# A change to a kernel

A Trainium2 kernel in raw Bass. Each change is traced through the code before it is run; then its result is given, and at the end why.

## The inputs

From the reference program:

~~~python
D_MODEL = 1024
BATCH = 1
SEQ = 256
DEPTH = 2
GRID_W = 64
CTX_LEN = 256
HEAD_DIM = 64
ATTN_WIDTH = D_MODEL // 2
N_Q_HEADS = ATTN_WIDTH // HEAD_DIM
N_KV_HEADS = N_Q_HEADS // 4
GQA_GROUP = N_Q_HEADS // N_KV_HEADS
KV_WIDTH = N_KV_HEADS * HEAD_DIM
POOL_WINDOWS = (2, 4, 8, 16)
N_POOL_GROUPS = len(POOL_WINDOWS)
POOL_WIDTH = D_MODEL // 4
POOL_GROUP = POOL_WIDTH // N_POOL_GROUPS
N_FOURIER_GROUPS = 4
FOURIER_WIDTH = D_MODEL // 4
FOURIER_GROUP = FOURIER_WIDTH // N_FOURIER_GROUPS
MIX_WIDTH = ATTN_WIDTH + POOL_WIDTH + FOURIER_WIDTH
Q_END = ATTN_WIDTH
K_END = Q_END + KV_WIDTH
KV_END = K_END + KV_WIDTH
POOL_END = KV_END + POOL_WIDTH
IN_WIDTH = POOL_END + FOURIER_WIDTH
D_FF = -(-8 * D_MODEL // (3 * 256)) * 256
Q_BLOCK = 128
ROPE_THETA = 10000.0
EPS = 1e-6
CONV_WIDTH = 512
CONV_K = 31
N_HEADS = 8
QK_DIM = 64
V_DIM = 2 * QK_DIM
ATTN_WIDTH_2 = N_HEADS * V_DIM
QK_COLS = N_HEADS * 2 * QK_DIM
D_FF_2 = 4 * D_MODEL
ROPE_BASE = 10000.0
CONV_OFF = 0
def setup_inputs(seed=0):
    out = dict(first_inputs(seed))
    for name, value in second_inputs(seed + 1).items():
        if name != "x":
            out[name + "_2"] = value
    return out
def setup_inputs(seed=0):
    import zlib
    import numpy as np
    out = dict(_drawn_inputs(seed))
    spreads = {}
    factors = {'b_ada': 2.813,
     'g_mix': 5.12,
     'g_ffn': 3.017,
     'q_gain': 8.0,
     'k_gain': 8.0,
     'pool_scale': 7.207,
     'norm1_g_2': 8.0,
     'b_gate_2': 64.0,
     'q_norm_g_2': 28.929,
     'k_norm_g_2': 25.067,
     'lam_q_2': 3.752,
     'lam_k_2': 3.771,
     'attn_norm_g_2': 64.0,
     'b_dw_2': 64.0,
     'conv_ln_g_2': 64.0,
     'conv_ln_b_2': 64.0,
     'norm2_g_2': 6.733}
    for name, (base, spread) in spreads.items():
        noise = np.random.default_rng([zlib.crc32(name.encode()), seed]).standard_normal(out[name].shape)
        drawn = base * np.exp(spread * noise) if base else spread * noise
        out[name] = __import__('jax').numpy.asarray(drawn.astype(out[name].dtype))
    for name, factor in factors.items():
        out[name] = (out[name] * factor).astype(out[name].dtype)
    return out
~~~

## The kernel

This version passes the check below. Parts that the changes do not touch are left out, as marked.

~~~python
from contextlib import ExitStack
import numpy as np
import concourse.bass as bass
from concourse import mybir
P = 128
F32 = mybir.dt.float32
F32R = mybir.dt.float32r
ALU = mybir.AluOpType
ACT = mybir.ActivationFunctionType
AX_X = mybir.AxisListType.X
D = 1024
KD = D // P
NX = 256
NT = 512
HD = 64
# ... lines 16 to 22 left out
PPAD = 8
# ... lines 24 to 27 left out
ADA_BANKS = 3
# ... lines 29 to 31 left out
    by_k = False
    def __init__(self, kind=None, i=None, number=None, layer=None, src=None, k0=None, nk=None, n=None, role=None, m=None,
                 gain=None, func=None, dst=None, dst_free=None, other=None, free=None, gate=None, wk0=None, tile=None,
                 k=None, ready=None, mat=None, q=None, slot=None, slot_free=None, norm_done=None, block=None, item=None,
                 bank=None, half=None, which=None, stream=None, what=None, idx=None, h=None, j=None, glu=None, ev=None,
                 first=None, qslot=None, kslot=None, vslot=None, c0=None, keys=None, steps=None, units=None,
                 blocks=None, place=None, total=None, psum=None, sq=None, r=None, made=None,
                 ox=None, todo=None):
        self.kind, self.i, self.number, self.layer, self.src, self.k0 = kind, i, number, layer, src, k0
        self.nk, self.n, self.role, self.m, self.gain, self.func = nk, n, role, m, gain, func
        self.dst, self.dst_free, self.other, self.free, self.gate, self.wk0 = dst, dst_free, other, free, gate, wk0
        self.tile, self.k, self.ready, self.mat, self.q, self.slot = tile, k, ready, mat, q, slot
        self.slot_free, self.norm_done, self.block, self.item, self.bank, self.half = slot_free, norm_done, block, item, bank, half
        self.which, self.stream, self.what, self.idx, self.h, self.j = which, stream, what, idx, h, j
        self.glu, self.ev, self.first, self.qslot, self.kslot, self.vslot = glu, ev, first, qslot, kslot, vslot
        self.c0, self.keys, self.steps, self.units, self.blocks, self.place = c0, keys, steps, units, blocks, place
        self.todo = todo
        self.total, self.psum, self.sq, self.r, self.made, self.ox = total, psum, sq, r, made, ox
# ... lines 50 to 52 left out
    for layer in range(LAYERS):
        first = layer < 2
# ... lines 55 to 64 left out
def plan():
# ... lines 66 to 68 left out
    last = {}
    used = {}
    def signal(name, n=1):
        c[name] = c.get(name, 0) + n
        return name, c[name]
# ... lines 74 to 77 left out
        before = last.get((resource, slot))
        last[resource, slot] = release
        return slot, before
    def use_aux(s):
        s.aux_value = signal("aux_read")[1]
        s.aux_free = ("aux_read", s.aux_value - 1)
        s.rd = after("aux_read")
    def step(kind, **kw):
        s = Step(kind=kind, i=counts.get(kind, 0), **kw)
        counts[kind] = s.i + 1
        steps.append(s)
        return s
# ... lines 90 to 105 left out
        s.mix = signal("mix_ready", n)
    def qk_block(layer, mat, m, n, gain, sq="sq"):
        s = wb(layer, mat, m, "act", 0, KD, n, "q", gain=gain, sq=sq)
        s.sq_free = last.get((sq, 0))
        s.qg, s.qg_free = take("qg", 2, None)
        return s
    def rstd(k, n, ready, mat="ones", sq="sq", q=None):
        s = step("rstd", k=k, n=n, ready=ready, mat=mat, sq=sq, q=q)
        use_aux(s)
        s.y_free = last.get(("y", 0))
        s.ms_free = after("rstd_done")
        if q:
            s.block = q.layer // 2
            s.turned = signal("turn_ready")
            s.pt, s.pt_free = take("pt", 2 if s.block == 0 else 1, signal("turn_read"))
        return s
    def newton(r):
        s = step("newton", r=r, n=r.n)
        r.done = signal("rstd_done")
        last[r.sq, 0] = r.done
        return r
# ... lines 127 to 147 left out
    def turn_probs(item):
        s = step("T", item=item)
        s.pt = []
        for h in range(2 if item.first else 1):
            ev = signal("pt_read")
            pt, free = take("pt", 2 if item.first else 1, ev)
# ... lines 154 to 156 left out
        item.pt = s.pt
# ... lines 158 to 188 left out
    before = None
# ... lines 190 to 194 left out
        before = None
# ... lines 196 to 198 left out
        s.pt, s.pt_free = take("pt", 2 if made.layer < 2 else 1, s.ev)
        last[src, 0] = s.ev
        return s
    def ada(layer, bank, half, k, psum="sc"):
        s = step("ada", layer=layer, bank=bank, half=half, k=k, psum=psum)
        s.used = signal("ada_used")
        raw.append(("ada", s))
        if (half, k) == (0, 0):
            s.sc_free = last.get(("sc", 0)) if psum == "sc" else last.get(("pt", 1))
        if (half, k) == (1, KD - 1):
            s.mods = signal("mods_read")
            last[("sc", 0) if psum == "sc" else ("pt", 1)] = s.mods
            signal("mods_ready")
        return s
    def ada_list(layer, banks=range(ADA_BANKS)):
        return [(layer, b, h, k) for b in banks for h in range(2) for k in range(KD)]
# ... lines 215 to 223 left out
    def norm(layer, which, n, fill=(), r=None):
        r = r or newton(rstd(D, n, after("square_added")))
        for f in fill:
            f()
        s = step("nx", layer=layer, which=which, n=n, norm_done=r.done)
        s.act_free = ("wb_done", len(blocks))
        s.x0 = c.get("xn_ready", 0)
        signal("xn_ready", KD)
        s.h0 = c.get("xh_ready", 0)
        signal("xh_ready", KD)
        s.a0 = c.get("act_ready", 0)
        signal("act_ready", KD)
        last["y", 0] = after("act_ready")
        s.mods = ("mods_ready", layer * ADA_BANKS + (1 if which == 1 else 3))
        return s
    def resid(layer, mat, m, k0, nk, n, gate, squares=False, **kw):
# ... lines 240 to 251 left out
    def ffn(layer, n, fill, next_n):
        first = layer < 2
        todo = []
        groups = hidden_groups(layer)
        state = {}
# ... lines 257 to 279 left out
        def down(g, m):
            def go():
                k0 = groups[g][0]
# ... lines 283 to 300 left out
        spread(todo[2:], [lambda a=a: ada(*a) for a in fill])
    def q_items(first, qslot, kslot, vslot, tile, context, ready):
        out = []
        for stream in range(2 if context else 1):
            for qt in range(2):
                c0 = stream * NX + qt * P
                keys = (NX, NT) if stream else (0, NT)
# ... lines 308 to 317 stand in the diff
        held = {}
        def block(name, *args):
            def go():
                held[name] = qk_block(layer, *args) if name[0] in "kq" else w(*args[:-1], **args[-1])
# ... lines 322 to 326 left out
        def finish(name, dst, slot):
# ... lines 328 to 353 left out
        made = {}
# ... lines 355 to 399 left out
        for t in range(4):
            its = q_items(True, t % 2, 0, 0, t, both, (held["k", "done"], held["q%d" % t, "done"], held["vt"]))
            rest = work[t * per:(t + 1) * per]
            if t < 3:
                name = "q%d" % (t + 1)
                q = [block(name, "w_q", t + 1, n, "qg"), turn_norm(name), finish(name, "qT", (t + 1) % 2)]
# ... lines 406 to 408 left out
        last["kT", 0] = after("scores_done")
        last["v", 0] = after("pv_done")
        for m in range(KD):
# ... lines 412 to 421 stand in the diff
        tap_value = [0] * 4
        def conv_taps(count):
            todo = []
            for _ in range(count):
# ... lines 426 to 429 left out
                tap_value[t] = signal("tap_done")[1]
                todo.append((t, taps_done[t], before_it))
                taps_done[t] += 1
            if todo:
                step("tap", todo=todo, n=n, layer=layer, glu=[g.rel for g in glu])
        for t in range(4):
            g = w("w_cg", t, n, "sg", func=ACT.Sigmoid)
            g.qg, g.qg_free = take("sgl", 2, None)
            a = w("w_ca", t, n, "glu", other=g, free=last.get(("cz", 0)))
            if t == 0:
                together(g, a)
            last["sgl", g.qg] = a.rel
# ... lines 442 to 457 stand in the diff
            s.h0 = c.get("ln_h", 0)
# ... lines 459 to 472 stand in the diff
                held["k", h] = qk_block(layer, "w_k", h, NT, "kg", sq="sqo")
            def v_block():
                held["v", h] = w("w_v", h, NT, "v", dst="vf", dst_free=last.get(("vf", 0)))
            def q_block():
                held["q", h] = qk_block(layer, "w_q", h, n, "qg")
            def k_norm():
                held["k", h] = qk_norm(held["k", h])
            def q_norm():
# ... lines 481 to 485 left out
            def q_done():
                held["qr", h] = qk_finish(held["q", h], "qT", h % 2, last.get(("qT", h % 2)))
            return [q_block, k_block, q_norm, q_done, v_block, k_norm, k_done, v_turn]
        def out_norm(h):
            def square():
                s = step("osq", n=n, slot=h % 2)
                s.ready = held["o", h]
                s.sq_free = last.get(("sq", 0))
                s.done = signal("o_squared")
                held["os", h] = s.done
            def total():
                held["or", h] = rstd(P, n, held["os", h])
            def scale():
                r = newton(held["or", h])
                s = step("ox", n=n, h=h, norm_done=r.done, layer=layer, slot=h % 2)
                s.x = signal("ox_ready")
                s.hi = signal("ox_hi")
                last["y", 0] = s.x
                s.mix_free = None if h < 4 else ("wb_done", state["yconv_end"])
                held["ox", h] = s
            def low():
                s = step("oxlo", ox=held["ox", h])
                finish_mix(s)
                last["o", h % 2] = s.mix
# ... lines 510 to 516 stand in the diff
        for f in head_work(0):
# ... lines 518 to 525 stand in the diff
                it.oslot = h % 2
            def mark(h=h):
                held["o", h - 1] = after("o_ready")
            q_block, k_block, q_norm, q_done, v_block, k_norm, k_done, v_turn = head_work(h + 1) if h < 7 else [lambda: None] * 8
            square, total, scale, low = out_norm(h - 1) if h else [lambda: None] * 4
            mark = mark if h else lambda: None
            if both:
                groups = [[q_block], [], [mark, q_norm, q_done, k_block], [square], [k_norm, k_done, v_block],
                          [total, v_turn], [scale], [low]]
# ... lines 535 to 550 stand in the diff
            attend(its, [lambda g=g: [f() for f in g] for g in groups])
            last["kT", h % 2] = after("scores_done")
# ... lines 553 to 562 stand in the diff
        s.h0 = c.get("xh_ready", 0)
        signal("xh_ready", KD)
        s.a0 = c.get("act_ready", 0)
        signal("act_ready", KD)
        last["cz", 0] = after("act_ready")
        for m in range(KD):
# ... lines 569 to 575 stand in the diff
        norm_square(m, NT, None)
    r = rstd(D, NT, after("square_added"))
    for a in ada_list(0, [0])[8:]:
        ada(*a)
    newton(r)
# ... lines 581 to 589 stand in the diff
    stream, w_at = [], 0
    marks = {id(x): entry for entry in raw for x in [entry[1]]}
    extra = [e for e in raw if e[0] == "ctx2"]
    seen_wb = [s for s in steps if s.kind == "wb"]
    def split_upto(n):
        nonlocal w_at
        while w_at < min(n, len(blocks)):
            stream.append(("w", w_at))
# ... lines 598 to 621 left out
PLAN = plan()
def build(nc, xin, ctx2, vec, cvec, lamv, wsmall, const, stream, out):
# ... lines 624 to 626 left out
    with ExitStack() as ctx:
# ... lines 628 to 635 left out
        mix_lo = sb("mix_lo", [P, KD, NT], F32R)
# ... lines 637 to 649 left out
        stage = sb("stage", [P, 5248])
# ... lines 651 to 654 left out
        qg = sb("qg", [P, 2, NT])
        sq = sb("sq", [P, NT])
        ms = sb("ms", [P, NT])
        rs = sb("rs", [P, NT])
# ... lines 659 to 669 left out
        aux = bank("aux")
# ... lines 671 to 674 left out
        ident, ones, heads = part(P), part(P), part(P)
        swap = [part(P), part(P)]
        rope_c, rope_s = [part(NX), None], [part(NX), None]
        rope_c[1], rope_s[1] = part(NX), part(NX)
        dft = part(2 * 2 * NX).rearrange("p (j n) -> p j n", j=2)
        chan_c, chan_s = part(HD), part(HD)
        inv = part(2 * NX).rearrange("p (i t) -> p i t", i=2)
# ... lines 682 to 687 stand in the diff
        p_out = stage[:, 1088:2112].rearrange("p (i n) -> p i n", i=2)
        f_in = stage[:, 2112:2624]
        f_tok = stage[:, 2624:3136].rearrange("p (t n) -> p t n", t=4)
        f_dft = stage[:, 3136:4160].rearrange("p (c n) -> p c n", c=2)
        p_sum = [stage[:, 4160:4704].rearrange("p (s n) -> p s n", s=2),
                 stage[:, 4704:5248].rearrange("p (s n) -> p s n", s=2)]
# ... lines 694 to 699 stand in the diff
            a = VEC[layer, name][0] + j
            return vecs[:, a:a + n]
        names = """wb_done out_act out_dve hi_ready lo_ready ada_used mods_read mods_ready square_done square_added
            aux_ready aux_read guess_ready rstd_done xn_ready xh_ready act_ready qk_ready windows_done pt_ready pt_read
            scores_done max_ready score_exp p_ready pv_done mix_ready lin_hi hid_hi relu_done tap_done o_ready
            o_squared ox_ready ox_hi ln_sum ln_sq ln_x ln_h s_done ln_done vec_in cond_in x_in const_in ctx2_in small_in stored
            silu_ready turn_ready turn_read dve_seq act_seq pool_seq bank_zero lam_ready sum_exp""".split()
        S = {n: ctx.enter_context(nc.semaphore(n)) for n in names}
        landed = [ctx.enter_context(nc.semaphore(f"landed{j}")) for j in range(RAW)]
        block = ctx.enter_context(nc.Block())
        def wait(eng, what):
            if what is not None and what[1] > 0:
                eng.wait_ge(S[what[0]], what[1])
# ... lines 713 to 718 left out
        def _(sp):
# ... lines 720 to 724 left out
            for kind, what in plan_.units:
                if kind == "ctx2":
                    wait(sp, what)
                    sp.dma_start(x[:, :, NX:NT], ctx2).then_inc(S["ctx2_in"], 16)
# ... lines 729 to 751 left out
        def _(pe):
# ... lines 753 to 757 left out
            for s in steps:
                if s.kind == "lam":
                    pe.wait_ge(S["const_in"], 16)
                    pe.wait_ge(S["lam_ready"], 1)
                    nc.tensor.matmul(pvb[:, 0:4], ones[0:HD, :], lam_prod[:, :], start=True, stop=True).then_inc(S["lam_ready"], 1)
                elif s.kind == "ada":
# ... lines 764 to 771 left out
                    for q in range(4):
                        ins = nc.tensor.matmul(ada_bank[32 * q:32 * q + 2, s.half * NX:(s.half + 1) * NX],
                                               cv[:, s.layer // 2, s.k, :], u[:, q], start=(s.k == 0), stop=(s.k == KD - 1))
                    ins.then_inc(S["ada_used"], 1)
                elif s.kind == "wb" and (s.mate is None or s.number < s.mate.number):
# ... lines 777 to 783 left out
                    for k in range(s.nk):
# ... lines 785 to 787 left out
                        for g in group:
                            assert g.n <= s.n and g.nk == s.nk
                            ps = outb[g.out][:, 0:g.n]
                            wl = w_lo[:, g.number % HL, k * P:(k + 1) * P]
                            wh = w_hi[:, g.number % HL, k * P:(k + 1) * P]
                            nc.tensor.matmul(ps, wl, xh, start=(k == 0), stop=False)
                            nc.tensor.matmul(ps, wh, xl, start=False, stop=False)
                            ins = nc.tensor.matmul(ps, wh, xh, start=False, stop=(k == s.nk - 1))
                            if k == s.nk - 1:
                                ins.then_inc(S["wb_done"], 1)
                elif s.kind == "rstd":
# ... lines 799 to 805 stand in the diff
                        nc.tensor.matmul(ptb[s.pt][:, 0:NX], swap[s.block], qg[:, s.q.qg, 0:NX], start=True, stop=True)\
                            .then_inc(S["turn_ready"], 1)
                elif s.kind == "tt":
                    src = vf if s.src == "vf" else f_in
                    wait(pe, s.ready)
                    wait(pe, s.pt_free)
                    for t in range(s.n // P):
                        ins = nc.tensor.transpose(ptb[s.pt][:, t * P:(t + 1) * P], src[:, t * P:(t + 1) * P], ident)
                    ins.then_inc(S["pt_ready"], 1)
                elif s.kind == "dft":
                    wait(pe, s.ready)
                    wait(pe, s.aux_free)
                    for j in range(2):
                        ins = nc.tensor.matmul(aux[:, :], f_tok[:, 2 * s.stream + j, :], dft[:, j, :], start=(j == 0), stop=(j == 1))
                    ins.then_inc(S["aux_ready"], 1)
                elif s.kind == "dfc":
                    wait(pe, s.ready)
                    wait(pe, s.aux_free)
                    for g in range(2):
                        rows = slice(HD * g, HD * g + HD)
                        nc.tensor.matmul(aux[rows, 0:s.n], chan_c[rows, :], f_dft[rows, 0, 0:s.n], start=True, stop=False)
                        ins = nc.tensor.matmul(aux[rows, 0:s.n], chan_s[rows, :], f_dft[rows, 1, 0:s.n], start=False, stop=True)
                    ins.then_inc(S["aux_ready"], 1)
                elif s.kind == "lin":
# ... lines 830 to 835 left out
                    for g in range(2):
                        rows = slice(HD * g, HD * g + HD)
                        ins = nc.tensor.matmul(aux[rows, 0:s.n], small[rows, w_at, :], src[rows], start=True, stop=True)
                    ins.then_inc(S["aux_ready"], 1)
                elif s.kind == "S":
# ... lines 841 to 845 left out
                    for h in range(2):
                        rows = slice(HD * h, HD * h + HD)
                        ins = nc.tensor.matmul(scb[h][:, 0:b - a], q_t[rows, it.qslot, it.c0:it.c0 + P],
                                               k_t[rows, it.kslot, a:b], start=True, stop=True)
                    ins.then_inc(S["scores_done"], 1)
                elif s.kind == "T":
# ... lines 852 to 854 left out
                    for h, t in enumerate(s.pt):
                        wait(pe, t.free)
                        for k in range((b - a) // P):
                            ins = nc.tensor.transpose(ptb[t.bank][:, k * P:(k + 1) * P], e_t[:, 2 * it.e + h, k * P:(k + 1) * P], ident)
                        ins.then_inc(S["pt_ready"], 1)
                elif s.kind == "PV":
                    it = s.item
                    a, b = it.keys
                    nk = (b - a) // P
                    wait(pe, it.ready[2])
                    wait(pe, s.pv_free)
                    for h, t in enumerate(it.pt):
                        wait(pe, t.ev)
                        rows = slice(HD * h, HD * h + HD) if it.first else slice(0, P)
                        for k in range(nk):
                            ins = nc.tensor.matmul(pvb[rows, 0:P], v_t[:, it.vslot, a // P + k, rows], p_t[:, t.slot, k, :],
                                                   start=(k == 0), stop=(k == nk - 1))
                    ins.then_inc(S["pv_done"], 1)
# ... lines 873 to 879 stand in the diff
            tables = [None]
            def exp_tables():
                if tables[0] != "exp":
                    nc.scalar.preload_act_table_set("natural_log_exp_and_others")
                    tables[0] = "exp"
            def link(ins):
                chain[0] += 1
                ins.then_inc(S["act_seq"], 1)
# ... lines 888 to 906 left out
            for s in steps:
# ... lines 908 to 913 left out
                elif s.kind == "wb":
                    split_hi(s.number + AHEAD)
                    hidden_hi()
                    ps = outb[s.out][:, 0:s.n]
                    if s.role == "q":
# ... lines 919 to 925 stand in the diff
                        act.wait_ge(S["wb_done"], s.number + 1)
                        dst = vf if s.dst == "vf" else f_in
                        nc.scalar.copy(dst[:, 0:s.n], ps).then_inc(S["out_act"], 1)
                    elif s.role == "pool":
                        wait(act, s.dst_free)
                        act.wait_ge(S["wb_done"], s.number + 1)
                        nc.scalar.copy(p_in[:, s.m, 0:s.n // NX, PPAD:PPAD + NX],
                                       ps.rearrange("p (s n) -> p s n", n=NX)).then_inc(S["out_act"], 1)
                    elif s.role == "sg":
                        wait(act, s.qg_free)
                        act.wait_ge(S["wb_done"], s.number + 1)
                        tables[0] = None
                        nc.scalar.activation(e_t[:, s.qg, 0:s.n], ps, s.func).then_inc(S["out_act"], 1)
                    elif s.role == "sig":
                        wait(act, s.qg_free)
# ... lines 941 to 946 left out
                    elif s.role == "sqr":
                        wait(act, s.sg_free)
                        act.wait_ge(S["wb_done"], s.number + 1)
                        nc.scalar.activation(e_t[:, s.sg, 0:s.n], ps, ACT.Relu).then_inc(S["relu_done"], 1)
                        held.append(s)
                elif s.kind == "nacc":
# ... lines 953 to 958 left out
                    if s.m:
                        wait(act, s.qg_free)
                        nc.scalar.activation(qg[:, s.qg, 0:s.n], x[:, s.m, 0:s.n], ACT.Square).then_inc(S["square_done"], 1)
                    else:
                        wait(act, s.sq_free)
                        nc.scalar.activation(sq[:, 0:s.n], x[:, s.m, 0:s.n], ACT.Square).then_inc(S["square_done"], 1)
                elif s.kind == "rstd":
# ... lines 966 to 968 left out
                    act.wait_ge(S["aux_ready"], s.aux_value)
                    ln = nc.scalar.activation(rs[:, 0:s.n], aux[:, 0:s.n], ACT.Ln, scale=1.0 / s.k, bias=eps[:, 0:1])
                    ln.then_inc(S["ln_done"], 1)
                    nc.scalar.activation(ms[:, 0:s.n], aux[:, 0:s.n], ACT.Identity, scale=1.0 / s.k, bias=eps[:, 0:1])\
# ... lines 973 to 979 stand in the diff
                    c1 = 0 if s.which == 1 else 24
                    for m in range(KD):
                        act.wait_ge(S["xn_ready"], s.x0 + m + 1)
                        t = e_t[:, m % 2, :]
                        for h in halves(s.n):
                            cols = slice(h * NX, (h + 1) * NX)
                            ins = nc.scalar.activation(t[:, cols], t[:, cols], ACT.Identity,
                                                       scale=mods[:, s.layer, c1 + 8 + m, h:h + 1],
# ... lines 988 to 992 left out
                elif s.kind == "tt":
                    dst = v_t[:, s.slot[1], :, :] if s.slot[0] == "v" else f_tok
# ... lines 995 to 997 left out
                    nc.scalar.copy(dst[:, 0:nt, :], ptb[s.pt][:, 0:s.n].rearrange("p (t n) -> p t n", n=P)).then_inc(S["pt_read"], 1)
                elif s.kind == "lin":
                    act.wait_ge(S["aux_read"], s.aux_value)
                    nc.scalar.copy(mix_hi[:, s.tile, 0:s.n], vf[:, 0:s.n]).then_inc(S["lin_hi"], 1)
                elif s.kind == "E":
# ... lines 1003 to 1007 left out
                    for h in range(2):
                        ins = nc.scalar.activation(e_t[:, 2 * it.e + h, 0:n], scb[h][:, 0:n], ACT.Exp, scale=HD ** -0.5,
                                                   bias=smax[:, it.e, h:h + 1], accum_out=ssum[:, it.e, h:h + 1])
                    ins.then_inc(S["score_exp"], 1)
# ... lines 1012 to 1019 left out
                elif s.kind == "O" and s.item.first:
# ... lines 1021 to 1023 left out
                elif s.kind == "osq":
                    wait(act, s.ready)
                    wait(act, s.sq_free)
                    nc.scalar.activation(sq[:, 0:s.n], o_rows[s.slot][:, 0:s.n], ACT.Square).then_inc(S["o_squared"], 1)
                elif s.kind == "ox":
# ... lines 1029 to 1044 stand in the diff
                elif s.kind == "merge":
                    wait(act, s.s_done)
                    wait(act, s.act_free)
                    for m in range(KD):
                        nc.scalar.copy(act_hi[:, m, 0:s.n], merged[:, m, 0:s.n]).then_inc(S["xh_ready"], 1)
        @block.gpsimd
        def _(pool):
            chain = [0]
            def link(ins):
                chain[0] += 1
                ins.then_inc(S["pool_seq"], 1)
                pool.wait_ge(S["pool_seq"], chain[0])
            for s in steps:
# ... lines 1058 to 1062 left out
                for i in range(2):
# ... lines 1064 to 1071 left out
                    for g, t in enumerate((top, bottom)):
                        rows = slice(HD * g, HD * g + HD)
                        for h in range(ns):
                            dst = p_out[rows, i, h * NX:(h + 1) * NX]
                            link(nc.gpsimd.tensor_tensor(dst, t[rows, h, PPAD:PPAD + NX], inv[rows, i, :], ALU.mult))
                            ins = nc.gpsimd.tensor_tensor(dst, dst, u[rows, h, PPAD:PPAD + NX], ALU.subtract)
                            if (i, g, h) == (1, 1, ns - 1):
                                ins.then_inc(S["windows_done"], 1)
# ... lines 1080 to 1082 left out
        def _(dve):
            chain = [0]
            held = []
            def link(ins):
                chain[0] += 1
                ins.then_inc(S["dve_seq"], 1)
# ... lines 1089 to 1110 left out
            for s in steps:
# ... lines 1112 to 1135 left out
                elif s.kind == "wb":
                    ps = outb[s.out][:, 0:s.n]
# ... lines 1138 to 1148 left out
                    elif s.role == "sqr":
                        dve.wait_ge(S["relu_done"], s.relu[1])
                        wait(dve, s.hf_free)
                        nc.vector.tensor_tensor(e_t[:, 2 + s.hf, 0:s.n], e_t[:, s.sg, 0:s.n], ps, ALU.mult).then_inc(S["out_dve"], 1)
# ... lines 1153 to 1155 left out
                    elif s.role == "glu":
# ... lines 1157 to 1161 left out
                        nc.vector.tensor_tensor(z_pad[:, s.m, 0:s.n // NX, PAD:PAD + NX],
                                                e_t[:, s.other.qg, 0:s.n].rearrange("p (s n) -> p s n", n=NX),
                                                ps.rearrange("p (s n) -> p s n", n=NX), ALU.mult).then_inc(S["out_dve"], 1)
                    elif s.role == "resid":
                        wait(dve, s.mods)
                        dve.wait_ge(S["wb_done"], s.number + 1)
                        for h in halves(s.n):
                            cols = slice(h * NX, (h + 1) * NX)
                            ins = nc.vector.scalar_tensor_tensor(
                                out=x[:, s.m, cols], in0=ps[:, cols], scalar=mods[:, s.layer, s.gate + s.m, h:h + 1],
                                in1=x[:, s.m, cols], op0=ALU.mult, op1=ALU.add)
                        ins.then_inc(S["out_dve"], 1)
                    elif s.role == "yconv":
                        dve.wait_ge(S["out_act"], s.other.rel[1])
                        dve.wait_ge(S["wb_done"], s.number + 1)
                        nc.vector.tensor_tensor(merged[:, s.m, 0:s.n], qg[:, s.other.qg, 0:s.n], ps, ALU.mult).then_inc(S["out_dve"], 1)
                    elif s.role == "yattn":
# ... lines 1179 to 1183 left out
                        nc.vector.tensor_tensor(t, qg[:, s.other.qg, 0:s.n], ps, ALU.mult).then_inc(S["out_dve"], 1)
                        dve.wait_ge(S["out_dve"], s.rel[1])
                        nc.vector.tensor_tensor(merged[:, s.m, 0:s.n], merged[:, s.m, 0:s.n], t, ALU.add).then_inc(S["s_done"], 1)
                elif s.kind == "nacc" and s.m:
                    dve.wait_ge(S["square_done"], s.sq_done[1])
                    if s.acc[1] > 1:
                        dve.wait_ge(S["square_added"], s.acc[1] - 1)
                    nc.vector.tensor_tensor(sq[:, 0:s.n], sq[:, 0:s.n], qg[:, s.qg, 0:s.n], ALU.add).then_inc(S["square_added"], 1)
                elif s.kind == "rstd":
                    if s.q:
# ... lines 1194 to 1200 stand in the diff
                elif s.kind == "nx":
                    dve.wait_ge(S["rstd_done"], s.norm_done[1])
                    def xn(m):
                        nc.vector.tensor_tensor(e_t[:, m % 2, 0:s.n], x[:, m, 0:s.n], rs[:, 0:s.n], ALU.mult).then_inc(S["xn_ready"], 1)
# ... lines 1205 to 1219 left out
                elif s.kind == "rope":
# ... lines 1221 to 1223 left out
                    dst = (q_t if s.dst == "qT" else k_t)[:, s.slot, 0:s.n]
                    nc.vector.tensor_tensor(dst, g[:, 0:s.n], rs[:, 0:s.n], ALU.mult).then_inc(S["qk_ready"], 1)
                elif s.kind == "dft":
                    dve.wait_ge(S["aux_ready"], s.aux_value)
                    nc.vector.tensor_copy(f_dft[:, :, s.stream * NX:(s.stream + 1) * NX],
                                          aux[:, :].rearrange("p (c n) -> p c n", c=2)).then_inc(S["aux_read"], 1)
                elif s.kind == "dfc":
                    dve.wait_ge(S["aux_ready"], s.aux_value)
                    nc.vector.tensor_copy(f_chan[:, 0:s.n], aux[:, 0:s.n]).then_inc(S["aux_read"], 1)
                elif s.kind == "lin":
                    dve.wait_ge(S["aux_ready"], s.aux_value)
                    wait(dve, s.hf_free)
                    if s.what == "w_pool":
                        nc.vector.tensor_scalar(vf[:, 0:s.n], aux[:, 0:s.n], col(s.layer, "pscale", s.idx), None, ALU.mult)\
                            .then_inc(S["aux_read"], 1)
                    else:
                        nc.vector.tensor_copy(vf[:, 0:s.n], aux[:, 0:s.n]).then_inc(S["aux_read"], 1)
                elif s.kind == "linlo":
                    made = s.made
                    dve.wait_ge(S["lin_hi"], made.hi[1])
                    nc.vector.tensor_tensor(mix_lo[:, made.tile, 0:made.n], vf[:, 0:made.n], mix_hi[:, made.tile, 0:made.n].bitcast(F32),
                                            ALU.subtract).then_inc(S["mix_ready"], 1)
                elif s.kind == "S":
# ... lines 1247 to 1249 left out
                    for h in range(2):
                        ins = nc.vector.reduce_max(smax[:, it.e, h:h + 1], scb[h][:, 0:n], AX_X)
                    link(ins)
                    nc.vector.tensor_scalar(smax[:, it.e, :], smax[:, it.e, :], -(HD ** -0.5), None, ALU.mult).then_inc(S["max_ready"], 1)
                elif s.kind == "N":
# ... lines 1255 to 1260 left out
                    if it.first:
                        nc.vector.tensor_scalar(p0, p0, rec[:, 0:1], None, ALU.mult)
                        nc.vector.tensor_scalar(p1, p1, rec[:, 1:2], None, ALU.mult).then_inc(S["p_ready"], 1)
# ... lines 1264 to 1267 left out
                elif s.kind == "O":
# ... lines 1269 to 1271 left out
                    if it.first:
                        dve.wait_ge(S["lin_hi"], s.hi[1])
                        nc.vector.tensor_tensor(mix_lo[:, it.tile, cols], pvb[:, 0:P], mix_hi[:, it.tile, cols].bitcast(F32),
                                                ALU.subtract).then_inc(S["mix_ready"], 1)
# ... lines 1276 to 1278 left out
                elif s.kind == "ox":
                    dve.wait_ge(S["rstd_done"], s.norm_done[1])
                    o = o_rows[s.slot][:, 0:s.n]
                    nc.vector.tensor_tensor(o, o, rs[:, 0:s.n], ALU.mult).then_inc(S["ox_ready"], 1)
                elif s.kind == "oxlo":
                    made = s.ox
                    dve.wait_ge(S["ox_hi"], made.hi[1])
                    n = made.n
                    nc.vector.scalar_tensor_tensor(out=mix_lo[:, made.h, 0:n], in0=o_rows[made.slot][:, 0:n], scalar=col(made.layer, "og"),
                                                   in1=mix_hi[:, made.h, 0:n].bitcast(F32), op0=ALU.mult, op1=ALU.subtract)\
                        .then_inc(S["mix_ready"], 1)
                elif s.kind == "tap":
                    for t, j, before in s.todo:
                        n = s.n // NX
                        src = z_pad[:, t, 0:n, j:j + NX]
                        dst = z_sum[:, t, 0:s.n].rearrange("p (s n) -> p s n", n=NX)
                        w = col(s.layer, "w_dw", t * CONV_K + j)
                        if j == 0:
                            wait(dve, s.glu[t])
                            nc.vector.tensor_scalar(dst, src, w, col(s.layer, "b_dw", t), ALU.mult, ALU.add).then_inc(S["tap_done"], 1)
                        else:
                            dve.wait_ge(S["tap_done"], before)
                            nc.vector.scalar_tensor_tensor(out=dst, in0=src, scalar=w, in1=dst, op0=ALU.mult, op1=ALU.add)\
# ... lines 1302 to 1336 stand in the diff
                elif s.kind == "merge":
                    for m in range(KD):
                        dve.wait_ge(S["xh_ready"], s.h0 + m + 1)
                        nc.vector.tensor_tensor(act_lo[:, m, 0:s.n], merged[:, m, 0:s.n], act_hi[:, m, 0:s.n].bitcast(F32),
                                                ALU.subtract).then_inc(S["act_ready"], 1)
def weight_block(inputs, layer_of, mat, m, k0, nk):
    first = layer_of < 2
# ... lines 1344 to 1350 left out
        elif mat in ("w_k", "w_v", "w_pl", "w_fr"):
# ... lines 1352 to 1365 left out
        if mat in at:
# ... lines 1367 to 1373 left out
def pack_stream(inputs):
    layer_of = {s.number: s.layer for s in PLAN.steps if s.kind == "wb"}
    parts = []
    for kind, what in PLAN.units:
        if kind == "w":
            mat, m, k0, nk = PLAN.blocks[what]
# ... lines 1380 to 1386 left out
def constants():
# ... lines 1388 to 1405 left out
    both = np.concatenate([np.cos(turn), np.sin(turn)], axis=1)
# ... lines 1407 to 1409 left out
    scale = 1 / np.sqrt(NX * HD)
# ... lines 1411 to 1415 left out
    parts.append(np.repeat(counts, HD, axis=0).reshape(2, P, NX).transpose(1, 0, 2).reshape(P, -1))
# ... lines 1417 to 1422 left out
    for layer in range(LAYERS):
# ... lines 1424 to 1429 left out
            put(layer, "qg", np.tile(inputs["q_gain"][i], 2)[:, None])
# ... lines 1431 to 1436 left out
            put(layer, "qg", np.tile(inputs["q_norm_g_2"][i], 2)[:, None])
# ... lines 1438 to 1472 left out
~~~

## The check

Each version is built for the chip and then run in the instruction-level simulator with its race detector on. The run must end, and the outputs must be finite and agree with the reference within bounds. A version can fail by a data race, a semaphore race, a deadlock, NaN or inf, wrong values, a read of memory that it has not written, or a refusal by the build. The simulator fills memory that was never written with NaN and refuses most reads of bytes that still belong to an earlier tile. The race detector takes semaphore waits and drains, with what follows from them, as order. Queue order serves between TensorE's matmuls and transposes, except in the row-tile case below; on another engine it does not order a compute instruction's write after an earlier compute instruction's read, whatever the distance. It also counts as data races, when nothing orders them, two engines on one PSUM bank and 32-partition quadrant, reads included; two matmuls from different row tiles of one tiling mode into one bank and quadrant; and two Pool instructions in which different Q7 cores both read or both write the same 16 partitions, the cores being counted from each operand's start partition. A wait on an engine's compute instruction covers its earlier compute instructions. Most reads of SBUF or PSUM bytes last written under another tensor's name are refused, padding included.

## Change 1, to the kernel above

~~~diff
--- before.py
+++ after.py
@@ -308,10 +308,10 @@
                 out.append(Step(first=first, qslot=qslot, kslot=kslot, vslot=vslot, tile=tile, c0=c0,
                                            keys=keys, ready=ready))
         return out
-    def layer_first(layer, ada_head=(), gap=(), r=None):
+    def layer_first(layer, ada_head=(), gap=(), r=None, first=()):
         both = layer == 0
         n = NT if both else NX
-        norm(layer, 1, NT, r=r)
+        norm(layer, 1, NT, [lambda a=a: ada(*a) for a in first], r)
         if not both:
             raw.append(("ctx2", ("act_ready", c["act_ready"])))
         w = lambda mat, m, n, role, **kw: wb(layer, mat, m, "act", 0, KD, n, role, **kw)
@@ -412,10 +412,10 @@
             s = resid(layer, "w_out", m, 0, KD, n, 16)
             norm_square(m, n, s.rel)
         norm(layer, 2, n, [lambda a=a: ada(*a) for a in gap])
-    def layer_second(layer, ada_head=()):
+    def layer_second(layer, ada_head=(), first=(), gap=()):
         both = layer == 2
         n = NT if both else NX
-        norm(layer, 1, NT)
+        norm(layer, 1, NT, [lambda a=a: ada(*a, psum="pt") for a in first])
         w = lambda mat, m, n, role, **kw: wb(layer, mat, m, "act", 0, KD, n, role, **kw)
         glu = []
         taps_done = [0] * 4
@@ -442,16 +442,23 @@
             glu.append(a)
             conv_taps(8)
         state = {}
-        def conv_norm():
+        def conv_mean():
             s = step("lnm", n=n, layer=layer)
-            s.sq_free = last.get(("sq", 0))
             s.sum = signal("ln_sum")
             s.taps = after("tap_done")
             use_aux(s)
+            state["mean"] = s
+        def conv_centre():
+            s = step("lnc", n=n, made=state["mean"])
             s.sqs = signal("ln_sq", 4)
-            s.vs = signal("ln_sum")
-            s.qg_free = [last.get(("qg", 0)), last.get(("qg", 1))]
-            r = newton(rstd(512, n, s.vs))
+            state["centred"] = s
+        def conv_squares():
+            s = step("lnv", n=n, made=state["centred"])
+            state["var"] = signal("ln_sum")
+        def conv_rstd():
+            state["r"] = rstd(512, n, state["var"], sq="z")
+        def conv_scale():
+            r = newton(state["r"])
             s = step("lnx", n=n, layer=layer, norm_done=r.done)
             s.x0 = c.get("ln_x", 0)
             signal("ln_x", 4)
@@ -459,14 +466,16 @@
             signal("ln_h", 4)
             finish_mix(s, 4)
             last["y", 0] = s.mix
-            last["qg", 0] = last["qg", 1] = s.mix
-        def gated(mat, gate_tile, m, k0, nk, role):
-            g = w("w_gt", gate_tile, n, "sig", tile=gate_tile)
+        def gate(tile):
+            g = w("w_gt", tile, n, "sig", tile=tile)
             g.qg, g.qg_free = take("qg", 2, None)
+            return g
+        def product(g, mat, m, k0, nk, role):
             y = wb(layer, mat, m, "mix", k0, nk, n, role, other=g)
             if role == "yattn":
                 y.done = signal("s_done")
             last["qg", g.qg] = y.rel
+            return y
         held = {}
         def head_work(h):
             def k_block():
@@ -510,7 +519,7 @@
             return [square, total, scale, low]
         def gated_conv(m):
             def go():
-                gated("w_conv_out", m, m, 4, 4, "yconv")
+                product(gate(m), "w_conv_out", m, 4, 4, "yconv")
                 state["yconv_end"] = len(blocks)
             return go
         ada_left = [lambda a=a: ada(*a, psum="pt") for a in ada_head]
@@ -518,8 +527,6 @@
             f()
             conv_taps(4)
         for h in range(8):
-            if h == 4:
-                conv_norm()
             its = q_items(False, h % 2, h % 2, h % 2, h, both, (held["kr", h].done, held["qr", h].done, held["vt", h].ev))
             for it in its:
                 it.layer = layer
@@ -535,16 +542,25 @@
             else:
                 groups = [[q_block], [k_block, q_norm, q_done], [mark, k_norm, k_done, square, v_block],
                           [total, v_turn, scale, low]]
+            if h == 3:
+                groups[-2].append(conv_mean)
+                groups[-1].insert(0, conv_centre)
             if h == 4:
+                if both:
+                    groups[0].append(conv_squares)
+                    groups[1] += [conv_rstd, conv_scale]
+                else:
+                    groups[0].append(conv_squares)
+                    groups[1] = [conv_rstd, k_block, conv_scale, q_norm, q_done]
                 late = groups[-4:] if both else groups[-2:]
                 for m in range(KD):
                     late[m * len(late) // KD].append(gated_conv(m))
-            ada_now = ada_left[:12]
+            ada_now = ada_left[:8]
             ada_left = ada_left[len(ada_now):]
             for j, g in enumerate(groups):
-                if h < 4:
+                if h < 4 and conv_mean not in g and conv_centre not in g:
                     left = 4 * CONV_K - sum(taps_done)
-                    slots = (4 - h) * len(groups)
+                    slots = (4 - h) * len(groups) - 2
                     g.append(lambda now=-(-left // slots): conv_taps(now))
                 a, b = j * len(ada_now) // len(groups), (j + 1) * len(ada_now) // len(groups)
                 g += ada_now[a:b]
@@ -553,10 +569,18 @@
             last["v", h % 2] = ("pv_done", c.get("pv_done", 0) + 1)
         attend_last()
         held["o", 7] = after("o_ready")
-        for f in out_norm(7):
-            f()
+        square, total, scale, low = out_norm(7)
+        square()
+        gates = [gate(KD)]
+        total()
+        gates.append(gate(KD + 1))
+        scale()
+        low()
         for m in range(KD):
-            gated("w_attn_out", KD + m, m, 0, KD, "yattn")
+            if m > 1:
+                gates.append(gate(KD + m))
+            y = product(gates[m], "w_attn_out", m, 0, KD, "yattn")
+            y.by_k = m == 0
         s = step("merge", n=n)
         s.act_free = ("wb_done", len(blocks))
         s.s_done = after("s_done")
@@ -569,7 +593,7 @@
             s = wb(layer, "w_out2", m, "act", 0, KD, n, "resid", gate=16)
             s.mods = ("mods_ready", layer * ADA_BANKS + 2)
             norm_square(m, n, s.rel)
-        norm(layer, 2, n)
+        norm(layer, 2, n, [lambda a=a: ada(*a, psum="pt") for a in gap])
     for a in ada_list(0, [0])[:8]:
         ada(*a)
     for m in range(KD):
@@ -581,9 +605,9 @@
     step("lam")
     layer_first(0, [lambda a=a: ada(*a) for a in ada_list(0, [1, 2])], ada_list(1)[:8], r)
     ffn(0, NT, ada_list(1)[8:], NT)
-    layer_first(1, gap=ada_list(2)[:8])
-    ffn(1, NX, ada_list(2)[8:], NT)
-    layer_second(2, ada_list(3))
+    layer_first(1, [lambda a=a: ada(*a) for a in ada_list(2)[8:16]], ada_list(2)[16:24], first=ada_list(2)[:8])
+    ffn(1, NX, ada_list(2)[24:], NT)
+    layer_second(2, ada_list(3)[8:40], first=ada_list(3)[:8], gap=ada_list(3)[40:])
     ffn(2, NT, [], NT)
     layer_second(3)
     ffn(3, NX, [], 0)
@@ -682,6 +706,7 @@
         row = NX + 2 * PAD
         z_pad = stage[:, 0:8 * row].rearrange("p (t s n) -> p t s n", t=4, s=2)
         z_sum = stage[:, 8 * row:8 * row + 4 * NT].rearrange("p (t n) -> p t n", t=4)
+        z_sq = stage[:, 0:4 * NT].rearrange("p (t n) -> p t n", t=4)
         merged = stage[:, 0:KD * NT].rearrange("p (m n) -> p m n", m=KD)
         prow = NX + 2 * PPAD
         p_in = stage[:, 0:4 * prow].rearrange("p (i s n) -> p i s n", i=2, s=2)
@@ -694,6 +719,7 @@
         f_chan = o_t
         spare = dft.rearrange("p j n -> p (j n)")
         sq_o = spare[:, 0:NT]
+        squares_of = {"sq": sq, "sqo": sq_o, "z": z_sq[:, 0, :]}
         o_rows = [o_t[:, :], spare[:, NT:2 * NT]]
         ada_turn = stage[:, 4336:4848]
         def col(layer, name, j=0, n=1):
@@ -799,7 +825,7 @@
                     wait(pe, s.ready)
                     wait(pe, s.aux_free)
                     m = heads if s.mat == "heads" else ones
-                    squares = sq if s.sq == "sq" else sq_o
+                    squares = squares_of[s.sq]
                     nc.tensor.matmul(aux[:, 0:s.n], m, squares[:, 0:s.n], start=True, stop=True).then_inc(S["aux_ready"], 1)
                     if s.q:
                         wait(pe, s.pt_free)
@@ -873,7 +899,7 @@
                 elif s.kind == "lnm":
                     pe.wait_ge(S["ln_sum"], s.sum[1])
                     wait(pe, s.aux_free)
-                    nc.tensor.matmul(aux[:, 0:s.n], ones, sq[:, 0:s.n], start=True, stop=True).then_inc(S["aux_ready"], 1)
+                    nc.tensor.matmul(aux[:, 0:s.n], ones, z_sq[:, 0, 0:s.n], start=True, stop=True).then_inc(S["aux_ready"], 1)
         @block.scalar
         def _(act):
             chain = [0]
@@ -919,7 +945,7 @@
                         wait(act, s.sq_free)
                         wait(act, s.qg_free)
                         act.wait_ge(S["wb_done"], s.number + 1)
-                        nc.scalar.activation((sq if s.sq == "sq" else sq_o)[:, 0:s.n], ps, ACT.Square)
+                        nc.scalar.activation(squares_of[s.sq][:, 0:s.n], ps, ACT.Square)
                         nc.scalar.activation(qg[:, s.qg, 0:s.n], ps, ACT.Copy, scale=col(s.layer, s.gain)).then_inc(S["out_act"], 1)
                     elif s.role == "v":
                         wait(act, s.dst_free)
@@ -973,7 +999,7 @@
                         .then_inc(S["aux_read"], 1)
                     act.wait_ge(S["ln_done"], s.i + 1)
                     link(nc.scalar.activation(rs[:, 0:s.n], rs[:, 0:s.n], ACT.Exp, scale=-0.5))
-                    squares = sq if s.sq == "sq" else sq_o
+                    squares = squares_of[s.sq]
                     nc.scalar.activation(squares[:, 0:s.n], rs[:, 0:s.n], ACT.Square).then_inc(S["guess_ready"], 1)
                 elif s.kind == "nx":
                     wait(act, s.mods)
@@ -1029,16 +1055,14 @@
                     act.wait_ge(S["ox_ready"], s.x[1])
                     wait(act, s.mix_free)
                     nc.scalar.activation(mix_hi[:, s.h, 0:s.n], o_rows[s.slot][:, 0:s.n], ACT.Copy, scale=col(s.layer, "og")).then_inc(S["ox_hi"], 1)
-                elif s.kind == "lnm":
-                    act.wait_ge(S["aux_read"], s.aux_value)
-                    for f in s.qg_free:
-                        wait(act, f)
-                    for t, dst in enumerate((sq, qg[:, 0, :], qg[:, 1, :], ms)):
-                        nc.scalar.activation(dst[:, 0:s.n], z_sum[:, t, 0:s.n], ACT.Square).then_inc(S["ln_sq"], 1)
+                elif s.kind == "lnc":
+                    act.wait_ge(S["aux_read"], s.made.aux_value)
+                    for t in range(4):
+                        nc.scalar.activation(z_sq[:, t, 0:s.n], z_sum[:, t, 0:s.n], ACT.Square).then_inc(S["ln_sq"], 1)
                 elif s.kind == "lnx":
                     for t in range(4):
                         act.wait_ge(S["ln_x"], s.x0 + t + 1)
-                        b = qg[:, t % 2, 0:s.n]
+                        b = z_sq[:, t, 0:s.n]
                         tables[0] = None
                         link(nc.scalar.activation(b, b, ACT.Silu, scale=col(s.layer, "ln_g", t), bias=col(s.layer, "ln_b", t)))
                         nc.scalar.copy(mix_hi[:, 4 + t, 0:s.n], b).then_inc(S["ln_h"], 1)
@@ -1194,7 +1218,7 @@
                         dve.wait_ge(S["turn_ready"], s.turned[1])
                         nc.vector.tensor_tensor(turn[:, :], rope_s[s.block], ptb[s.pt][:, 0:NX], ALU.mult).then_inc(S["turn_read"], 1)
                 elif s.kind == "newton":
-                    a, b, r = ms[:, 0:s.n], (sq if s.r.sq == "sq" else sq_o)[:, 0:s.n], rs[:, 0:s.n]
+                    a, b, r = ms[:, 0:s.n], squares_of[s.r.sq][:, 0:s.n], rs[:, 0:s.n]
                     dve.wait_ge(S["guess_ready"], s.r.i + 1)
                     link(nc.vector.scalar_tensor_tensor(out=b, in0=a, scalar=-0.5, in1=b, op0=ALU.mult, op1=ALU.mult))
                     nc.vector.scalar_tensor_tensor(out=r, in0=b, scalar=1.5, in1=r, op0=ALU.add, op1=ALU.mult).then_inc(S["rstd_done"], 1)
@@ -1302,35 +1326,36 @@
                                 .then_inc(S["tap_done"], 1)
                 elif s.kind == "lnm":
                     z = [z_sum[:, t, 0:s.n] for t in range(4)]
-                    a = sq[:, 0:s.n]
+                    a = z_sq[:, 0, 0:s.n]
                     dve.wait_ge(S["tap_done"], s.taps[1])
-                    wait(dve, s.sq_free)
                     link(nc.vector.tensor_tensor(a, z[0], z[1], ALU.add))
                     link(nc.vector.tensor_tensor(a, a, z[2], ALU.add))
                     nc.vector.tensor_tensor(a, a, z[3], ALU.add).then_inc(S["ln_sum"], 1)
-                    dve.wait_ge(S["aux_ready"], s.aux_value)
+                elif s.kind == "lnc":
+                    dve.wait_ge(S["aux_ready"], s.made.aux_value)
                     for t in range(4):
-                        ins = nc.vector.scalar_tensor_tensor(out=z[t], in0=aux[:, 0:s.n], scalar=-1.0 / 512, in1=z[t],
+                        z = z_sum[:, t, 0:s.n]
+                        ins = nc.vector.scalar_tensor_tensor(out=z, in0=aux[:, 0:s.n], scalar=-1.0 / 512, in1=z,
                                                              op0=ALU.mult, op1=ALU.add)
                     ins.then_inc(S["aux_read"], 1)
-                    for t, b in ((1, qg[:, 0, 0:s.n]), (2, qg[:, 1, 0:s.n]), (3, ms[:, 0:s.n])):
-                        dve.wait_ge(S["ln_sq"], s.sqs[1] - 3 + t)
-                        ins = nc.vector.tensor_tensor(a, a, b, ALU.add)
+                elif s.kind == "lnv":
+                    a = z_sq[:, 0, 0:s.n]
+                    for t in range(1, 4):
+                        dve.wait_ge(S["ln_sq"], s.made.sqs[1] - 3 + t)
+                        ins = nc.vector.tensor_tensor(a, a, z_sq[:, t, 0:s.n], ALU.add)
                         if t < 3:
                             link(ins)
                     ins.then_inc(S["ln_sum"], 1)
                 elif s.kind == "lnx":
                     dve.wait_ge(S["rstd_done"], s.norm_done[1])
                     def zn(t):
-                        nc.vector.tensor_tensor(qg[:, t % 2, 0:s.n], z_sum[:, t, 0:s.n], rs[:, 0:s.n], ALU.mult).then_inc(S["ln_x"], 1)
+                        nc.vector.tensor_tensor(z_sq[:, t, 0:s.n], z_sum[:, t, 0:s.n], rs[:, 0:s.n], ALU.mult).then_inc(S["ln_x"], 1)
                     def zlo(t):
                         dve.wait_ge(S["ln_h"], s.h0 + t + 1)
-                        nc.vector.tensor_tensor(mix_lo[:, 4 + t, 0:s.n], qg[:, t % 2, 0:s.n],
+                        nc.vector.tensor_tensor(mix_lo[:, 4 + t, 0:s.n], z_sq[:, t, 0:s.n],
                                                 mix_hi[:, 4 + t, 0:s.n].bitcast(F32), ALU.subtract).then_inc(S["mix_ready"], 1)
                     zn(0)
                     for t in range(1, 4):
-                        if t > 1:
-                            dve.wait_ge(S["mix_ready"], s.mix[1] - 5 + t)
                         zn(t)
                         zlo(t - 1)
                     zlo(3)
~~~

### Trace

1. Hunks in order.
- `layer_first` gains `first`, run as `ada` fills inside `norm` on `sc`.
- `layer_second` gains `first` and `gap`, run as `ada` fills on `pt`.
- `conv_norm` splits into `conv_mean` (lnm), `conv_centre` (lnc), `conv_squares` (lnv), `conv_rstd` and `conv_scale` (lnx).
- `gated` splits into `gate` and `product`.
- Head 3 carries mean and centre, head 4 carries the rest; tap slots shrink by 2; `ada_left[:8]` replaces 12.
- The tail interleaves two gates with `out_norm(7)`; `by_k` is set on the first yattn.
- Top-level calls redistribute `ada_list(2)` and `ada_list(3)`.
- `z_sq` is `stage[:, 0:2048]`, and `squares_of` gets "z".
- PE, ACT and DVE handlers use `z_sq` in place of `sq`, `qg` and `ms`.

2. Ada coverage. `ada_list` gives 3*2*8 = 48 entries. Layer 2: [:8] in the norm, [8:16] as head, [16:24] as gap, [24:] in `ffn(1)`: all 48, in order. Layer 3: [:8], [8:40] at 8 per head for heads 0 to 3, then [40:] in the second norm. All 48 again. Each cut falls on a half-bank boundary; since the entries stay in order, half 0 is complete before half 1's `start=(s.k == 0)` clears the bits. The PSUM page of the Trainium skill says that such a clear leaves data alone, and finished half-0 columns receive no further accumulation.

3. Is PSUM bank pt 1 free across layer 2? `take("pt", 2 if made.layer < 2 else 1, ...)` and the rstd form `2 if s.block == 0 else 1` keep the later layers on slot 0. The first ada, at (0,0), reads `last.get(("pt", 1))`, which holds layer 1's last release. Later banks see `s.mods`. Closed for pt. For layer 1, half 0 sits in sc from the norm until the head fills. Where `ada_head` is placed in `layer_first` is left out. Layer 0 already ran 32 head fills there on sc; the printed lines do not show a score step between the halves.

4. Layer 3 norm 1 needs `mods_ready` 10 and layer 2 norm 2 needs 9. Layer 2's three banks end in `ffn(1)`, giving 9; bank 0 of layer 3 ends in head 0, giving 10. No wait is starved.

5. Does `z_sq` overlap something live? With z_sum ending where `ada_turn` begins, 8*row + 2048 = 4336 gives row 286 and z_pad 0:2288. So `z_sq` lies inside z_pad and clear of z_sum at 2288. It must not be written before the last tap has read z_pad. Tap count in head 3, both: 8 groups, `slots = 8 - 2 = 6`, groups 0 to 5 each get ceil(left/6), so all remaining taps come before group 6, which holds `conv_mean`. In layer 3: 4 groups, slots 2, groups 0 and 1 finish the taps, and mean is in group 2. In heads 0 to 2 `left` is fixed when the groups are made, and any remainder flows to head 3. lnm then has `dve.wait_ge(S["tap_done"], s.taps[1])` with every tap counted.

6. lnm to lnc. DVE links two adds into z_sq[0]; the third increments ln_sum. PE waits on `s.sum` and reads `z_sq[:, 0, 0:s.n]`. lnc on DVE waits `aux_ready`, so its in-place writes of z_sum follow lnm's reads through PE. ACT waits `aux_read` of the same value, then squares into z_sq[0..3]. PE's read of z_sq[0] is over, since aux_read follows aux_ready. Does another aux user slip between mean and centre? Mean is last in groups[-2], centre first in groups[-1]; attention S, T and PV use scb, ptb and pvb. The next aux user waits `aux_free`.

7. lnv. With base b, sqs = b+4. t=1 waits b+2, t=2 waits b+3, t=3 waits b+4. Squares 0 and 1 are there for the first add, and the adds are linked. The third increments ln_sum, the second signal of the layer, matching `state["var"]`.

8. rstd with "z". PE waits `s.ready` (ln_sum) and aux, and reads z_sq[0]. ACT waits aux_ready and writes its guess into z_sq[0]; the reader is finished. newton waits `guess_ready`, links its first write, and raises rstd_done. rs and ms: `y_free` and `ms_free` are taken from the previous newton and user; in layer 3 only `k_block` stands between conv_rstd and conv_scale, and it writes "sqo" and qg. `q_norm` follows with y set to `s.mix`. q_block's squares in sq survive, since nothing in the conv path touches sq now.

9. lnx. DVE waits rstd_done before zn(0) overwrites z_sq[0], which covers newton's read of b. zn(1..3) overwrite squares that lnv read earlier on DVE, covered by the same wait. Four separate slots replace two, so is the dropped `mix_ready` wait needed? No: zn(2) no longer reuses zn(0)'s bytes. ACT waits `ln_x`, links Silu and copies; zlo waits ln_h. The inputs are fp32 SBUF, legal.

10. merged overlaps z_sq (m 0..3) and z_sum (m 4..7). The first yconv product reads mix tiles 4 to 7, which finish with zlo(3); the mix wait itself is in lines left out. DVE then waits wb_done before writing merged. Late groups (4 to 7, or 2 and 3) come after conv_scale in group 1, in plan order.

11. qg in the tail. Gates KD and KD+1 take the two slots; product 0 releases the first with `last["qg", g.qg] = y.rel`, and gate KD+2 is made after product 1. No third holder exists. The gates precede `total()` in every engine's list, so no cyclic wait appears. Head 4: q and k take the slots, and k_done precedes the first gated conv.

12. `y.by_k = m == 0`: the attribute exists in the passing class, but its use in PE's wb branch is left out, so the per-k mapping to mix_ready for tiles 0 to 7 cannot be checked. The counters themselves rise on DVE in plan order (lnx's four, then heads).

13. Weighing. No printed line leads to a failure. The hidden places are the mix wait of step 10, `by_k` on mix and the sc placement in layer 1. The riskiest new access is z_sq over z_pad, closed by `dve.wait_ge(S["tap_done"], s.taps[1])` with the `- 2` in slots. The forecast is a pass.

Verdict before the run: it passes the check (chance of passing: 75 in 100).

### Result

The version passed the check.

## Why change 1 passed

A near version deadlocked:

~~~text
DeadlockException: Deadlock detected!
simulate(): machine quiescent with 21 timeline(s) still parked — deadlock:
  core 0 I-1118: parked on SemWait { wait: SyncWait { sync_type: semaphore, id: 104, ant_name: Some("lo_ready"), wait_mode: sem_ge_imm, wait_value: Some(335), wait_reg: None }, receive_overhead_ns: 0 }
  core 0 I-12551: parked on SemWait { wait: SyncWait { sync_type: semaphore, id: 111, ant_name: Some("aux_read"), wait_mode: sem_ge_imm, wait_value: Some(74), wait_reg: None }, receive_overhead_ns: 29 }
[cut]
~~~

From that version to this one:

~~~diff
--- before.py
+++ after.py
@@ -545,5 +545,5 @@
             if h == 3:
                 groups[-2].append(conv_mean)
-                groups[-1].append(conv_centre)
+                groups[-1].insert(0, conv_centre)
             if h == 4:
                 if both:
~~~

The weak place is the shared PSUM bank `aux` in layer 3, head 3. `conv_mean` ends `groups[-2]` and calls `use_aux`, so the bank is released only when DVE's `lnc` does `ins.then_inc(S["aux_read"], 1)`. The last group is `[total, v_turn, scale, low]`, and `total` is an `rstd` whose PE step does `wait(pe, s.aux_free)`. `groups[-1].insert(0, conv_centre)` puts that release ahead of `total` and `scale` in DVE's program.

With `append`, `lnc` comes after them. PE's `rstd` then waits for the mean's `aux_read`, and ACT waits for that matmul's `aux_ready`. DVE stops in `scale`'s `newton` at `dve.wait_ge(S["guess_ready"], s.r.i + 1)`, ahead of the `lnc` that would release `aux`. The three engines wait in a ring.

The instruction parked on `aux_read` at 74 is likely that PE step; the message names neither engine nor step, and the `lo_ready` wait is likely a consequence. In layer 2 the last group is `[low]`, with `total` earlier, so the append would not close this ring there (not run alone). The rule comes from the code's own waits and each engine's program order.

The reuse of `stage` as `z_sq` is kept right by finishing the taps before `conv_mean` and by `dve.wait_ge(S["tap_done"], s.taps[1])`.

On a chip. No chip run of this version is shown, and a pass in the simulator leaves that open.

The trace in hindsight. The forecast was right. Step 6 decided it: it asked whether another aux user falls between mean and centre, though it did not trace the ring that would follow.

Step 6's "Mean is last in groups[-2]" fails in layer 2, where `g += ada_now[a:b]` appends one `ada` behind it; that step uses pt, not aux. Step 11's "The gates precede `total()`" is false: `gate(KD)` does, `gate(KD + 1)` comes between `total()` and `scale()`. Step 12's "lnx's four, then heads" is false: heads 0 to 2 run `low` before head 4's `lnx`.

Steps 3, 10 and 12 left doubts on unprinted lines: the `sc` placement, the mix wait and `by_k`. The pass settles these for this check.

To carry over. When a step that fills a shared PSUM bank is split from the step that releases it, check that in every engine's program the release comes before anything that depends on the bank's next user, and do so for each layer's own group layout.
